# Tail of the last expert block in the MoE phase: where the final pair's transpose of the hidden tile sits among the down-projection matmuls on the tensor engine

A Trainium2 kernel in raw Bass, reviewed for correctness before it was run.

## The reference

~~~python
import math
import jax
import jax.numpy as jnp
from jax import lax
import numpy as np
D_MODEL = 1024
BATCH = 1
SEQ = 256
DEPTH = 2
N_MIXERS = 2
N_EVEN = (DEPTH + 1) // 2
N_ODD = DEPTH // 2
NORM_EPS = 1e-6
RWKV_HEAD_DIM = 64
RWKV_HEADS = D_MODEL // RWKV_HEAD_DIM
LORA_DECAY = 64
LORA_AAA = 64
LORA_MV = 32
LORA_GATE = 160
LNX_EPS = 64e-5
N_SHIFT_MIX = 6
S5_GROUP = 16
S5_GROUPS = D_MODEL // S5_GROUP
S5_STATE = 64
S5_DT_MIN = 1e-3
S5_DT_MAX = 1e-1
S5_EIG_MAX = -1e-4
D_FF = 2816
N_EXPERTS = 8
TOP_K = 2
D_EXPERT = 3584
MOE_BLOCK = 256
kernel_name = 'rwkv7_s5_moe_hybrid'
def rmsnorm(x, g):
    xf = x.astype(jnp.float32)
    y = xf * lax.rsqrt(jnp.mean(xf * xf, axis=-1, keepdims=True) + NORM_EPS)
    return (y * g.astype(jnp.float32)).astype(x.dtype)
def token_shift(x):
    return jnp.pad(x, ((0, 0), (1, 0), (0, 0)))[:, :-1]
def wkv7_scan(r, decay, k, v, a_vec, b_vec):
    bsz, _, nh, nd = r.shape
    def step(state, inp):
        r_t, w_t, k_t, v_t, a_t, b_t = inp
        sa = jnp.einsum('bhij,bhj->bhi', state, a_t)
        state = (state * w_t[:, :, None, :] + sa[..., None] * b_t[:, :, None, :]
                 + v_t[..., None] * k_t[:, :, None, :])
        return state, jnp.einsum('bhij,bhj->bhi', state, r_t)
    seq = tuple(jnp.moveaxis(t.astype(jnp.float32), 1, 0) for t in (r, decay, k, v, a_vec, b_vec))
    s0 = jnp.zeros((bsz, nh, nd, nd), jnp.float32)
    _, y = lax.scan(step, s0, seq)
    return jnp.moveaxis(y, 0, 1)
def rwkv7_time_mix(x, mu, w_rkv, w0, w1, w2, a0, a1, a2, g1, g2, k_k, k_a, r_k,
                   lnx_w, lnx_b, w_o, v_first, v_mix):
    bsz, seqlen, dim = x.shape
    heads = lambda t: t.reshape(bsz, seqlen, RWKV_HEADS, RWKV_HEAD_DIM)
    xx = token_shift(x) - x
    xs = x[None] + xx[None] * mu[:, None, None, :]
    r, k, v = jnp.einsum('sbtc,scd->sbtd', xs[:3], w_rkv)
    xv, xw, xa, xg = xs[2], xs[3], xs[4], xs[5]
    log_w = -jax.nn.softplus(-(w0 + jnp.tanh(xw @ w1) @ w2).astype(jnp.float32)) - 0.5
    decay = jnp.exp(-jnp.exp(log_w))
    if v_mix is None:
        v_first = v
    else:
        v0, v1, v2 = v_mix
        v = v + (v_first - v) * jax.nn.sigmoid(v0 + (xv @ v1) @ v2)
    a = jax.nn.sigmoid(a0 + (xa @ a1) @ a2)
    g = jax.nn.sigmoid(xg @ g1) @ g2
    kk = heads((k * k_k).astype(jnp.float32))
    kk = kk / jnp.maximum(jnp.linalg.norm(kk, axis=-1, keepdims=True), 1e-12)
    k = k * (1.0 + (a - 1.0) * k_a)
    rh, kh, vh, ah = heads(r), heads(k), heads(v), heads(a)
    y = wkv7_scan(rh, heads(decay), kh, vh, -kk, kk * ah)
    mean = jnp.mean(y, axis=-1, keepdims=True)
    var = jnp.mean((y - mean) ** 2, axis=-1, keepdims=True)
    y = (y - mean) * lax.rsqrt(var + LNX_EPS)
    y = (y * lnx_w.reshape(RWKV_HEADS, RWKV_HEAD_DIM).astype(jnp.float32)
         + lnx_b.reshape(RWKV_HEADS, RWKV_HEAD_DIM).astype(jnp.float32))
    bonus = jnp.sum(rh * kh * r_k, axis=-1, keepdims=True) * vh
    y = (y + bonus).reshape(bsz, seqlen, dim).astype(x.dtype)
    return (y * g) @ w_o, v_first
def _complex_scan_combine(earlier, later):
    a1r, a1i, b1r, b1i = earlier
    a2r, a2i, b2r, b2i = later
    return (a2r * a1r - a2i * a1i, a2r * a1i + a2i * a1r,
            a2r * b1r - a2i * b1i + b2r, a2r * b1i + a2i * b1r + b2i)
def s5_mixer(x, lam_re, lam_im, log_step, b_re, b_im, c_re, c_im, d_skip, w_glu, b_glu):
    bsz, seqlen, dim = x.shape
    f32 = jnp.float32
    u = x.astype(f32).reshape(bsz, seqlen, S5_GROUPS, S5_GROUP)
    lr = jnp.minimum(lam_re.astype(f32), S5_EIG_MAX)
    li = lam_im.astype(f32)
    dt = jnp.exp(log_step.astype(f32))[:, None]
    dr, di = lr * dt, li * dt
    abar_re = jnp.exp(dr) * jnp.cos(di)
    abar_im = jnp.exp(dr) * jnp.sin(di)
    num_re = jnp.expm1(dr) * jnp.cos(di) - 2.0 * jnp.sin(0.5 * di) ** 2
    den = lr * lr + li * li
    coef_re = (num_re * lr + abar_im * li) / den
    coef_im = (abar_im * lr - num_re * li) / den
    bre, bim = b_re.astype(f32), b_im.astype(f32)
    bbar_re = coef_re[..., None] * bre - coef_im[..., None] * bim
    bbar_im = coef_re[..., None] * bim + coef_im[..., None] * bre
    bu_re = jnp.einsum('btgc,gpc->btgp', u, bbar_re)
    bu_im = jnp.einsum('btgc,gpc->btgp', u, bbar_im)
    a_shape = (1, seqlen, S5_GROUPS, S5_STATE)
    elems = (jnp.broadcast_to(abar_re, a_shape), jnp.broadcast_to(abar_im, a_shape), bu_re, bu_im)
    _, _, h_re, h_im = lax.associative_scan(_complex_scan_combine, elems, axis=1)
    y = (jnp.einsum('btgp,gcp->btgc', h_re, c_re.astype(f32))
         - jnp.einsum('btgp,gcp->btgc', h_im, c_im.astype(f32)))
    y = y.reshape(bsz, seqlen, dim) + d_skip.astype(f32) * x.astype(f32)
    y = jax.nn.gelu(y).astype(x.dtype)
    z = y @ w_glu + b_glu
    return z[..., :dim] * jax.nn.sigmoid(z[..., dim:])
def swiglu(x, w_gate, w_up, w_down):
    return (jax.nn.silu(x @ w_gate) * (x @ w_up)) @ w_down
def moe_swiglu(x, router, w_gate, w_up, w_down):
    bsz, seqlen, dim = x.shape
    xt = x.reshape(-1, dim)
    n_tok = xt.shape[0]
    logits = (xt @ router).astype(jnp.float32)
    top_val, top_idx = lax.top_k(logits, TOP_K)
    gates = jax.nn.softmax(top_val, axis=-1)
    n_assign = n_tok * TOP_K
    expert_flat = top_idx.reshape(-1)
    token_flat = jnp.arange(n_assign, dtype=jnp.int32) // TOP_K
    gate_flat = gates.reshape(-1)
    order = jnp.argsort(expert_flat)
    exp_sorted = expert_flat[order]
    counts = jnp.bincount(expert_flat, length=N_EXPERTS)
    padded = (counts + MOE_BLOCK - 1) // MOE_BLOCK * MOE_BLOCK
    start = jnp.cumsum(counts) - counts
    pad_end = jnp.cumsum(padded)
    pad_start = pad_end - padded
    dest = pad_start[exp_sorted] + (jnp.arange(n_assign, dtype=jnp.int32) - start[exp_sorted])
    n_blocks = (n_assign + MOE_BLOCK - 1) // MOE_BLOCK + N_EXPERTS
    cap = n_blocks * MOE_BLOCK
    buf_tok = jnp.zeros((cap,), jnp.int32).at[dest].set(token_flat[order])
    buf_gate = jnp.zeros((cap,), jnp.float32).at[dest].set(gate_flat[order])
    block_start = jnp.arange(n_blocks, dtype=jnp.int32) * MOE_BLOCK
    block_expert = jnp.minimum(jnp.searchsorted(pad_end, block_start, side='right'), N_EXPERTS - 1)
    def block_ffn(args):
        tok, gate, e = args
        xb = xt[tok]
        h = jax.nn.silu(xb @ w_gate[e]) * (xb @ w_up[e])
        return (h @ w_down[e]) * gate[:, None].astype(x.dtype)
    out_blocks = lax.map(block_ffn, (buf_tok.reshape(n_blocks, MOE_BLOCK),
                                     buf_gate.reshape(n_blocks, MOE_BLOCK), block_expert))
    y = jnp.zeros_like(xt).at[buf_tok].add(out_blocks.reshape(cap, dim))
    return y.reshape(bsz, seqlen, dim)
def setup_inputs(seed: int = 0) -> dict:
    key = jax.random.key(seed)
    ks = iter(jax.random.split(key, 48))
    nrm = lambda shape, scale: scale * jax.random.normal(next(ks), shape, jnp.float32)
    uni = lambda shape, lo, hi: jax.random.uniform(next(ks), shape, jnp.float32, lo, hi)
    D, H, N = D_MODEL, RWKV_HEADS, RWKV_HEAD_DIM
    G, P, Q = S5_GROUPS, S5_STATE, S5_GROUP
    NE, NO, NR = N_EVEN, N_ODD, N_EVEN - 1
    E, F, FE = N_EXPERTS, D_FF, D_EXPERT
    return {
        'x': nrm((BATCH, SEQ, D), 1.0),
        'norm_mix': 1.0 + nrm((DEPTH, D), 0.02),
        'norm_ffn': 1.0 + nrm((DEPTH, D), 0.02),
        'final_norm': 1.0 + nrm((D,), 0.02),
        'rwkv_mu': uni((NE, N_SHIFT_MIX, D), 0.0, 1.0),
        'rwkv_w_rkv': nrm((NE, 3, D, D), D ** -0.5),
        'rwkv_w0': uni((NE, D), -6.0, -1.0),
        'rwkv_w1': nrm((NE, D, LORA_DECAY), D ** -0.5),
        'rwkv_w2': nrm((NE, LORA_DECAY, D), 0.1 * LORA_DECAY ** -0.5),
        'rwkv_a0': nrm((NE, D), 0.5),
        'rwkv_a1': nrm((NE, D, LORA_AAA), D ** -0.5),
        'rwkv_a2': nrm((NE, LORA_AAA, D), 0.1 * LORA_AAA ** -0.5),
        'rwkv_g1': nrm((NE, D, LORA_GATE), D ** -0.5),
        'rwkv_g2': nrm((NE, LORA_GATE, D), LORA_GATE ** -0.5),
        'rwkv_k_k': 0.85 + nrm((NE, D), 0.05),
        'rwkv_k_a': 1.0 + nrm((NE, D), 0.05),
        'rwkv_r_k': nrm((NE, H, N), 0.1),
        'rwkv_lnx_w': 1.0 + nrm((NE, D), 0.05),
        'rwkv_lnx_b': nrm((NE, D), 0.01),
        'rwkv_w_o': nrm((NE, D, D), D ** -0.5),
        'rwkv_v0': 1.0 + nrm((NR, D), 0.1),
        'rwkv_v1': nrm((NR, D, LORA_MV), D ** -0.5),
        'rwkv_v2': nrm((NR, LORA_MV, D), 0.1 * LORA_MV ** -0.5),
        's5_lam_re': -0.5 + nrm((NO, G, P), 0.01),
        's5_lam_im': jnp.pi * jnp.arange(P, dtype=jnp.float32) + nrm((NO, G, P), 0.01),
        's5_log_step': uni((NO, G), math.log(S5_DT_MIN), math.log(S5_DT_MAX)),
        's5_b_re': nrm((NO, G, P, Q), (2.0 * Q) ** -0.5),
        's5_b_im': nrm((NO, G, P, Q), (2.0 * Q) ** -0.5),
        's5_c_re': nrm((NO, G, Q, P), (2.0 * P) ** -0.5),
        's5_c_im': nrm((NO, G, Q, P), (2.0 * P) ** -0.5),
        's5_d': nrm((NO, D), 1.0),
        's5_w_glu': nrm((NO, D, 2 * D), D ** -0.5),
        's5_b_glu': nrm((NO, 2 * D), 0.01),
        'ffn_gate': nrm((NE, D, F), D ** -0.5),
        'ffn_up': nrm((NE, D, F), D ** -0.5),
        'ffn_down': nrm((NE, F, D), F ** -0.5),
        'moe_router': nrm((NO, D, E), D ** -0.5),
        'moe_gate': nrm((NO, E, D, FE), D ** -0.5),
        'moe_up': nrm((NO, E, D, FE), D ** -0.5),
        'moe_down': nrm((NO, E, FE, D), FE ** -0.5),
    }
def reference(x, norm_mix, norm_ffn, final_norm,
              rwkv_mu, rwkv_w_rkv, rwkv_w0, rwkv_w1, rwkv_w2, rwkv_a0, rwkv_a1, rwkv_a2,
              rwkv_g1, rwkv_g2, rwkv_k_k, rwkv_k_a, rwkv_r_k, rwkv_lnx_w, rwkv_lnx_b, rwkv_w_o,
              rwkv_v0, rwkv_v1, rwkv_v2,
              s5_lam_re, s5_lam_im, s5_log_step, s5_b_re, s5_b_im, s5_c_re, s5_c_im, s5_d,
              s5_w_glu, s5_b_glu,
              ffn_gate, ffn_up, ffn_down,
              moe_router, moe_gate, moe_up, moe_down):
    h = x
    v_first = None
    for i in range(DEPTH):
        j = i // N_MIXERS
        hn = rmsnorm(h, norm_mix[i])
        if i % N_MIXERS == 0:
            v_mix = None if j == 0 else (rwkv_v0[j - 1], rwkv_v1[j - 1], rwkv_v2[j - 1])
            mix, v_first = rwkv7_time_mix(
                hn, rwkv_mu[j], rwkv_w_rkv[j], rwkv_w0[j], rwkv_w1[j], rwkv_w2[j],
                rwkv_a0[j], rwkv_a1[j], rwkv_a2[j], rwkv_g1[j], rwkv_g2[j],
                rwkv_k_k[j], rwkv_k_a[j], rwkv_r_k[j], rwkv_lnx_w[j], rwkv_lnx_b[j],
                rwkv_w_o[j], v_first, v_mix)
        else:
            mix = s5_mixer(hn, s5_lam_re[j], s5_lam_im[j], s5_log_step[j], s5_b_re[j],
                           s5_b_im[j], s5_c_re[j], s5_c_im[j], s5_d[j], s5_w_glu[j], s5_b_glu[j])
        h = h + mix.astype(h.dtype)
        hn = rmsnorm(h, norm_ffn[i])
        if i % 2 == 0:
            ffn = swiglu(hn, ffn_gate[j], ffn_up[j], ffn_down[j])
        else:
            ffn = moe_swiglu(hn, moe_router[j], moe_gate[j], moe_up[j], moe_down[j])
        h = h + ffn.astype(h.dtype)
    return rmsnorm(h, final_norm)
_drawn_inputs = setup_inputs
def setup_inputs(seed=0):
    import zlib
    import numpy as np
    out = dict(_drawn_inputs(seed))
    spreads = {}
    factors = {'final_norm': 3.002,
     'rwkv_w1': 3.835,
     'rwkv_w2': 8.0,
     'rwkv_lnx_b': 3.3,
     's5_lam_re': 6.373,
     's5_c_re': 2.839,
     's5_b_glu': 4.363}
    for name, (base, spread) in spreads.items():
        noise = np.random.default_rng([zlib.crc32(name.encode()), seed]).standard_normal(out[name].shape)
        drawn = base * np.exp(spread * noise) if base else spread * noise
        out[name] = jnp.asarray(drawn.astype(out[name].dtype))
    for name, factor in factors.items():
        out[name] = (out[name] * factor).astype(out[name].dtype)
    return out
~~~

## The kernel before

This version failed with a data race:

~~~text
RaceCondition: Single-core race (core 0)
WRITE(MHH_172) without proper synchronization with prior op READ(MHH_172) which is PE instruction #9160, but this WRITE is only synchronized with PE instructions through #9155.
Prior Instruction I-13474 :  PE Matmult out=[dt.float32@PS_set+1536:[[4096, 128], [1, 512]]] in=[dt.float32r@LOB2_162_set+1536:[[2048, 128], [1, 512]], dt.float32r@MHH_172_set+128:[[256, 128], [1, 128]]] start_tensor_calc=False stop_tensor_calc=False tile_size=(128, 128) tile_position=(0, 0) 
Current Instruction I-3195 : ACT Activation wait:S[ht_ps]>=R[Activation_tmp_3190] out=[dt.float32r@MHH_172_set:[[256, 128], [1, 256]]] in=[dt.float32@PS_set+2048:[[4096, 128], [1, 256]], 0, 1, 0] func=ActivationFunctionType.Copy  update:S[m_hh]++1
~~~

Parts that the change does not touch are left out, as marked.

~~~python
from contextlib import ExitStack
import math
import numpy as np
import concourse.bass as bass
from concourse import mybir
F32 = mybir.dt.float32
I32 = mybir.dt.int32
U32 = mybir.dt.uint32
ALU = mybir.AluOpType
ACT = mybir.ActivationFunctionType
F32R = mybir.dt.float32r
AX_X = mybir.AxisListType.X
P = 128
D = 1024
T = 256
KC = D // P
HEADS, HD = 16, 64
FF, FE, NEXP = 2816, 3584, 8
STATES = 64
CH = 64
NORM_EPS, LNX_EPS = 1e-6, 64e-5
DECAY = math.exp(-0.5)
MAGIC = 1.5 * 2.0 ** 23
TWO_PI = 6.283185
NSQ = 16
NFFN = FF // P
NGLU = 8
NRING = 6
ORDER = (4, 5, 6, 7, 0, 1, 2, 3, *range(8, 16))
NG = 4
STEP = 4
NQ = 4
CHUNKS = T // STEP
FM = FE // P
NP = FM // 2
PAIR_SLOT = (0, 1, 2, 3, 0, 1, 2, 0, 1, 2, 0, 1, 2, 3)
WIDE, NARROW = 3 * D, 2 * D
LEVELS = 6
PARAMS = ["mix0", "mix1", "ffn0", "ffn1", "final", "mu0", "mu1", "mu2", "mu3", "mu4", "mu5", "w0", "a0",
          "k_k", "k_a", "r_k", "ln_w", "ln_b", "s5_d", "glu_a", "glu_b"]
C_ID, C_ONE, C_HEAD, C_M2, C_EYE, C_LVL = 0, 128, 256, 384, 512, 576
C_CUM = C_LVL + LEVELS * CH
C_IOTA = C_CUM + 128
C_TOK = C_IOTA + 128
C_E8 = C_TOK + 256
C_RST = C_E8 + 8
C_HSEL = C_RST + 512
C_END = C_HSEL + 128
SUM = slice(32, 32 + HEADS)
# ... lines 50 to 71 left out
def build(nc, xT, prm_d, con_d, wsq, wffn, wglu, wmoe, lora1_d, lora2_d, s5p_d, s5b_d, s5c_d, rout_d, out_d):
    with ExitStack() as ctx:
# ... lines 74 to 81 left out
        def S(name):
            if name not in names:
                names[name] = ctx.enter_context(nc.semaphore(name))
            return names[name]
        RING = at("RING", [P, NRING, NARROW], F32, 0)
        FRA = at("FRA", [P, 2, NARROW], F32, 0)
        FRB = at("FRB", [P, 2, D], F32, 16)
        WHI = at("WHI", [P, 2, WIDE], F32R, 24)
        WLO = at("WLO", [P, 2, WIDE], F32R, 48)
        GLUW = at("GLUW", [P, NGLU, NARROW], F32, 8)
        HT = at("HT", [P, KC, T], F32, 72)
        CON = at("CON", [P, C_END], F32, 80)
        PRM = at("PRM", [P, len(PARAMS) * KC], F32, off=80 * 1024 + C_END * 4)
        NT_OFF = 80 * 1024 + C_END * 4 + len(PARAMS) * KC * 4
        NT = at("NT", [P, T], F32, off=NT_OFF)
        ROUT = at("ROUT", [P, KC, 8], F32, off=NT_OFF + T * 4)
        RG = (NT_OFF + T * 4 + KC * 8 * 4 + 1023) // 1024
        r = lambda kb: RG + kb
        RR = at("RR", [P, KC, T], F32, r(0))
        KQ = at("KQ", [P, KC, T], F32, r(8))
        VV = at("VV", [P, KC, T], F32, r(16))
        SG = at("SG", [P, KC, T], F32, r(24))
        AG = at("AG", [P, KC, T], F32, r(32))
        KK = at("KK", [P, KC, T], F32, r(40))
        CS = at("CS", [P, KC, T], F32, r(48))
        WD = at("WD", [P, KC, T], F32, r(56))
        XW = at("XW", [P, KC, T], F32, r(48))
        XA = at("XA", [P, KC, T], F32, r(56))
        XK = at("XK", [P, KC, T], F32, r(64))
        XR = at("XR", [P, KC, T], F32, r(72))
        XG = at("XG", [P, KC, T], F32, r(80))
        XV = at("XV", [P, KC, T], F32, r(105))
        XX = at("XX", [P, KC, T], F32, r(88))
        HNP = at("HNP", [P, KC, T + 1], F32, r(96))
        LORA1 = at("LORA1", [P, KC, 288], F32, 48)
        LORA2 = at("LORA2", [P, 3, D], F32, 57)
        TL = at("TL", [P, T], F32, 69)
        NV = at("NV", [P, T], F32, 69)
        TG = at("TG", [P, 2, T], F32, 70)
        KSQ = at("KSQ", [P, KC, T], F32, r(88))
        KAM = at("KAM", [P, KC, T], F32, r(96))
        T3 = at("T3", [P, KC, T], F32, r(80))
        AR = at("AR", [P, KC, 2, 2, 2, CH], F32, r(64))
        WC = at("WC", [P, KC, 4], F32, off=r(116) * 1024)
        DW = at("DW", [P, 2, KC, CH], F32, r(112))
        VT = at("VT", [P, KC, 2, P], F32, r(0))
        KT = at("KTt", [P, KC, 2, P], F32, r(40))
        BT = at("BTt", [P, KC, 2, P], F32, r(48))
        MB = at("MB", [P, 2, NG, 8, CH], F32, r(88))
        MK = at("MK", [P, 2, NG, 8, CH], F32, 32)
        PA = [at(f"PA{n}", [P, 2, 8, 2, CH], F32, o) for n, o in enumerate((48, r(104)))]
        XI = at("XI", [P, NG, 8, CH], F32, r(32))
        ZI = at("ZI", [P, NG, 8, CH], F32, r(8))
        YS = at("YS", [P, NG, 8, CH], F32, r(24))
        LT = [at(f"LT{n}", [P, NG, 8, CH], F32, r(o)) for n, o in enumerate((56, 16))]
        GB = at("GB", [P, 2, KC, CH], F32, r(88))
        SS = at("SS", [P, 3, KC, CH], F32, r(56))
        RGS = at("RGS", [P, KC, 3, CH], F32, r(32))
        YY = at("YY", [P, KC, T], F32, r(16))
        GG = at("GG", [P, KC, T], F32, r(24))
        T1 = at("T1", [P, KC, T], F32, r(40))
        T2 = at("T2", [P, KC, T], F32, r(0))
        COS = at("COS", [P, 2 * NQ, T], F32, r(0))
        SIN = at("SIN", [P, 2 * NQ, T], F32, r(8))
        BD = [at(f"BD{n}", [P, 2, 32, 16], F32, o) for n, o in enumerate((r(0), r(4), r(8)))]
        CD = [at(f"CD{n}", [P, 2, 32, 16], F32, r(o)) for n, o in enumerate((96, 100, 104, 108))]
        BCT = [at(f"BCT{n}", [P, 32, 16], F32, r(o)) for n, o in enumerate((12, 14))]
        CW = at("CW", [P, STEP + 1, 2, 32, 32], F32, r(16))
        BK2 = at("BK2", [P, 2, 32, 32], F32, r(56))
        BK = [CW[:, STEP], CW[:, 0], BK2[:, :, :, :]]
        MAG = at("MAG", [P, 2 * NQ, T], F32, r(16))
        BBT = [at(f"BBT{n}", [P, 2, KC, P], F32, r(o)) for n, o in enumerate((80, 104, 96, 56))]
        TAP = [at(f"TAP{n}", [P, 4, STEP, 32], F32, off=80 * 1024 + o * 4) for n, o in enumerate((C_RST, C_M2))]
        PQ = at("PQ", [P, NQ, 2, T], F32, 0)
        FH = at("FH", [P, KC, T], F32R, r(64))
        FL = at("FL", [P, KC, T], F32R, r(72))
        HNF = at("HNF", [P, KC, T], F32, r(80))
        SA = at("SA", [P, 2, 2, T], F32, r(72))
        SB_ = at("SB", [P, 2, 2, T], F32, r(76))
        HN = at("HN", [P, KC, T], F32, r(64))
        SQB = at("SQB", [P, KC, T], F32, r(88))
        FSG = at("FSG", [P, 2, T], F32, r(88))
        FHF = at("FHF", [P, 2, T], F32, r(90))
        FHH = at("FHH", [P, 2, T], F32R, r(92))
        FHL = at("FHL", [P, 2, T], F32R, r(94))
        GSG = at("GSG", [P, 4, T], F32, r(88))
        GHF = at("GHF", [P, 4, T], F32, r(92))
        SGS = at("SGS", [P, 2, 2, T], F32, r(88))
        SPC = at("SPC", [P, 2, T], F32, r(92))
        SPS = at("SPS", [P, 2, T], F32, r(94))
        SQG = at("SQG", [P, KC, T], F32, r(56))
        S5P = at("S5P", [P, 3, 32], F32, r(112))
        S5T = at("S5T", [P, 21, 32], F32, off=r(112) * 1024 + 384)
        DD = at("DD", [P, KC, 32], F32, off=r(115) * 1024 + 512)
        E32 = at("E32", [P, 32], F32, off=r(115) * 1024 + 384)
        EXA = [at(f"EXA{n}", [P, 2, NARROW], F32, o) for n, o in enumerate((r(0), r(16), r(32), 0))]
        EXB = [at(f"EXB{n}", [P, 2, D], F32, o) for n, o in enumerate((r(48), r(100), 16, r(64)))]
        LOA = [at(f"LOA{n}", [P, 2, NARROW], F32R, o) for n, o in enumerate((r(0), r(16), r(32), 0))]
        LOB = [at(f"LOB{n}", [P, 2, D], F32R, o) for n, o in enumerate((r(48), r(100), 16, r(64)))]
        WH = at("WH", [P, 4, WIDE], F32R, 24)
        SEL = at("SEL", [P, 2, P], F32, r(60))
        SELT = at("SELT", [P, T], F32R, r(61))
        MSG = at("MSG", [P, 2, P], F32, r(62))
        MHF = at("MHF", [P, 2, P], F32, r(63))
        XTOK = at("XTOK", [P, 2, D], F32, r(72))
        XGH = at("XGH", [P, KC, P], F32R, r(80))
        XGL = at("XGL", [P, KC, P], F32R, r(84))
        MHH = at("MHH", [P, 2, P], F32R, r(88))
        MHL = at("MHL", [P, 2, P], F32R, r(89))
        OH = at("OH", [P, D], F32R, r(92))
        OL = at("OL", [P, D], F32R, r(96))
        SQE = at("SQE", [P, KC, T], F32, r(100))
        RT = at("RT", [P, 2, 16, 16], F32, r(109))
        POS = at("POS", [P, 2, 16], F32, r(111))
        GAT = at("GAT", [P, 2, 16], F32, off=r(111) * 1024 + 128)
        GSL = at("GSL", [P, 1], F32, off=r(111) * 1024 + 256)
        GCOL = at("GCOL", [P, 2, 1], F32, off=r(111) * 1024 + 384)
        META = at("META", [1, 24], I32, off=r(111) * 1024 + 416)
        OV = at("OV", [P, 16, 8], F32, off=r(111) * 1024 + 512)
        IDX = at("IDX", [P, 2, 8], U32, r(112))
        PS = ctx.enter_context(nc.psum_tensor("PS", [P, 8, 512], F32))
# ... lines 203 to 219 left out
        def expert_in(part, b, n):
            slot = PAIR_SLOT[n // 2]
            turn = PAIR_SLOT[:n // 2].count(slot) + 1
            return S(f"m{part}_in{slot}"), (b * PAIR_SLOT.count(slot) + turn) * 16
        def slot_before(p):
            return max(x for x in range(p - NP, p) if PAIR_SLOT[x % NP] == PAIR_SLOT[p])
        def after(b, p):
            return (b, p) if p < NP else (b + 1, p - NP)
        ROUNDS = {4: (0, 0), 5: (0, 2), 6: (None, 0), 8: (1, 0), 9: (1, 2), 10: (2, 0), 11: (2, 2), 12: (3, 0), 13: (3, 2)}
        TURNED = (0, 6, 10, 14)
        Y_BANK = (4, 0, 1, 2)
        RG_AT = (None, 0, 2, 1)
        G_BANK = (5, 6, 7, 3)
        W_BANK = (6, 0, 1, 2)
# ... lines 234 to 244 left out
        def _(sp):
# ... lines 246 to 261 left out
            for t in range(NFFN):
                if t < 2:
                    sp.wait_ge(S("used"), 15)
                else:
                    sp.wait_ge(S("f_alo"), 2 * (t - 1))
                sp.dma_start(FRA[:, t % 2, :], wffn[t][:, 0:NARROW]).then_inc(S(f"fa_in{t % 2}"), 16)
# ... lines 268 to 297 left out
            sp.wait_ge(S("meta"), 1)
            last_block = sp.value_load(META[0:1, 0:1], min_val=NEXP - 1, max_val=NEXP + 2)
            with sp.Fori(NEXP - 1, last_block + 1) as b:
                load_block(b, sp.value_load(META[0:1, bass.ds(b + 1, 1)], min_val=0, max_val=NEXP - 1))
            for n, h in enumerate(halves):
# ... lines 303 to 306 left out
        def _(act):
# ... lines 308 to 434 left out
            def round_back(t, x):
                if t in ROUNDS:
                    k, n = ROUNDS[t]
                    if k is None:
                        tap_back(n + x)
                    else:
                        turned_back(k, n + x)
            def between(t):
                if t in (1, 3, 4, 5):
                    n = (1, 3, 4, 5).index(t)
                    if n == 0:
                        act.wait_ge(S("zero"), 2)
                        act.wait_ge(S("c_in"), 32)
                    else:
                        act.wait_ge(S("bb"), 2 + 2 * n)
                    expand(CW[:, n], CD[n], 0)
# ... lines 451 to 520 left out
            def turned(b, p):
                act.wait_ge(S("ht_ps"), b * NP + p + 1)
                act.activation(flat(MHH[:, :, :]), PS[:, 4, 0:2 * P], ACT.Copy).then_inc(S("m_hh"), 1)
            def step(b, p, first, last):
                fresh = first and p == 0
                gate(b, p)
                if p == NP - 1 and not last:
                    gathered(b + 1)
                if p + 2 < NP or not last:
                    hi_a(*after(b, p + 2)[:1], 2 * after(b, p + 2)[1])
                if p == 0 and not first:
                    act.wait_ge(S("m_used"), b * NP)
                    act.activation(OH[:, :], flat(PS[:, 2:4, :]), ACT.Copy, scale=GSL[:, 0:1]).then_inc(S("o_hi"), 1)
                if p + 2 < NP or not last:
                    hi_a(after(b, p + 2)[0], 2 * after(b, p + 2)[1] + 1)
                turned(b, p)
                if p + 1 < NP or not last:
                    if not fresh:
                        act.wait_ge(S("m_used"), b * NP + p)
                    for e in range(2):
                        hi_b(after(b, p + 1)[0], 2 * after(b, p + 1)[1] + e)
                if p == 3:
                    act.wait_ge(S("selt_ps"), b + 1)
                    act.activation(SELT[:, :], PS[:, 7, 0:T], ACT.Copy).then_inc(S("selt"), 1)
            def steps(b, first, last):
                for p in range(NP):
                    step(b, p, first, last)
            hi_a(0, 2)
            hi_a(0, 3)
# ... lines 550 to 555 left out
            act.wait_ge(S("meta"), 1)
            last_block = act.value_load(META[0:1, 0:1], min_val=NEXP - 1, max_val=NEXP + 2)
            with act.Fori(NEXP - 2, last_block) as b:
                steps(b, False, False)
            steps(last_block, False, True)
            act.activation(NT[:, 0:1], ones[:, 0:1], ACT.Sqrt)
            for n in range(2):
# ... lines 563 to 569 left out
        def _(pe):
# ... lines 571 to 590 left out
            def project(m, part, x):
# ... lines 592 to 596 left out
                first = {0: 0, 1: 32, 2: 40}[m]
                products((half(part % 2, 0), half(part % 2, 1)), w, x, "mixed" if part == 0 else None, first)\
                    .then_inc(S("used"), 1)
            def lora_in(x, cols, out):
# ... lines 601 to 739 left out
            def solve(g):
                pe.wait_ge(S("z_sb"), 4 * (LEVELS - 1) + g + 1)
                if g == 0:
                    pe.wait_ge(S("y_sb"), 4 * (LEVELS - 1))
                else:
                    pe.wait_ge(S("ug_act"), g)
                    pe.wait_ge(S("ug_dve"), g)
# ... lines 747 to 751 left out
            def into_states(g):
# ... lines 753 to 772 left out
                for jj in range(2):
                    for c in (1, 2, 3):
                        for hh in range(2):
                            j, n, tok, bank = 2 * g + jj, unit_of(jj, c, hh), rows[c % 2], 2 + (c + 1) % 2
                            if c < 3:
                                pe.matmul(PS[rows[hh], bank, jj * CH:(jj + 1) * CH], ug[tok, g % 2, n, 1, :],
                                          BT[tok, j, c // 2, hh * HD:(hh + 1) * HD], start=True, stop=True)
                            cols = P + (jj if c == 2 else 2 * jj + c // 2) * CH
                            mm = pe.matmul(PS[rows[hh], bank, cols:cols + CH], ug[tok, g % 2, n, 1, :], MB[tok, 1, g, n, :],
                                           start=True, stop=True)
# ... lines 783 to 792 left out
            def own_outputs(g, odd):
# ... lines 794 to 799 left out
                elif g == 2:
                    pe.wait_ge(S("ug_dve"), NG)
                else:
                    pe.wait_ge(S("gb_sb"), NG)
                    pe.wait_ge(S("rg_sb"), 2 * NG)
                for jj in range(2):
                    for c2 in range(2):
                        for hh in range(2):
# ... lines 808 to 812 left out
                            mm = pe.matmul(out, PA[g // 2][tok, g % 2, n, 0, :], MB[tok, 1, g, n, :], start=False, stop=c == 0,
                                           skip_group_check=True)
                mm.then_inc(S("own_odd" if odd else "own"), 1)
            def gates(g):
                bank = G_BANK[g]
                if g == 3:
                    pe.wait_ge(S("padded"), 3)
                pe.wait_ge(*((S("rg_sb"), 2 * NG) if g == 3 else (S("s_sb"), g + 1)))
                for j in (2 * g, 2 * g + 1):
                    out = half(bank, j % 2)
# ... lines 823 to 877 left out
            def sums_of_pair(g):
                pe.wait_ge(*((S("yt_act"), g + 1) if g < 2 else (S("yt_dve"), g - 1)))
                for j in (2 * g, 2 * g + 1):
                    mm = pe.matmul(half(Y_BANK[g], j % 2), head_ones, YY[:, j, :], start=True, stop=True)
# ... lines 882 to 929 left out
            def ffn_gate_up(t):
                pe.wait_ge(S("f_alo"), 2 * t + (2 if t else 1))
                if t >= 3:
                    pe.wait_ge(S("f_mul"), t - 2)
                for h in range(2):
                    if t == 0 and h == 1:
                        pe.wait_ge(S("f_alo"), 2)
                    mm = three(half(t % 3, h), t % 2, h * D, lambda k: FH[:, k, :], lambda k: FL[:, k, :], KC, True, True,
                               t == 0 and h == 0)
                mm.then_inc(S("f_ps"), 1)
            def ffn_down(t):
                pe.wait_ge(S("f_blo"), t + 1)
                pe.wait_ge(S("f_hl"), t + 1)
                for n in range(KC):
                    mm = three(half(4 + n // 2, n % 2), t % 2, NARROW + n * P, lambda k: FHH[:, t % 2, :],
                               lambda k: FHL[:, t % 2, :], 1, t == 0 and n % 2 == 0, True)
                mm.then_inc(S("used"), 1)
            def turn_round(k, n):
# ... lines 948 to 965 left out
            def prepare(t, x):
                if t in ROUNDS:
                    k, n = ROUNDS[t]
                    if k is None:
                        tap_round(n + x)
                    else:
                        turn_round(k, n + x)
            for t in range(NFFN):
# ... lines 974 to 980 left out
            norm(2, SQB)
            by_step = lambda x: x.rearrange("p (n i) -> p n i", i=STEP)
            strip = lambda q: slice(32 * q, 32 * q + 32)
            def drive(part):
                for cc in range(4):
                    c = 4 * part + cc
                    if part == 0 or cc == 0:
                        pe.wait_ge(S("n_out"), 16 + (c + 1 if part == 0 else KC))
                    for m in range(2):
                        for i in range(STEP):
# ... lines 991 to 1039 left out
            for t in range(NGLU):
                if t < 4:
                    mm = glu_part(t, range(4, 8), False)
                else:
                    pe.wait_ge(*glu_in(t))
                    pe.wait_ge(S("g_mul"), t - 3)
                    mm = glu_part(t, range(8), True)
                mm.then_inc(S("glu_used"), 1)
                if t > 0:
                    norm_part(3, SQG, t - 1, t == 1, False)
            norm_part(3, SQG, NGLU - 1, False, True)
            pe.wait_ge(S("n_out"), 32)
            pe.wait_ge(S("rout_in"), 16)
            for b in range(2):
                for k in range(KC):
                    mm = pe.matmul(PS[:, 4, 8 * b:8 * b + 8], HN[:, k, b * P:(b + 1) * P], ROUT[:, k, :],
                                   start=k == 0, stop=k == KC - 1)
                mm.then_inc(S("logits"), 1)
            for b in range(2):
                for k in range(KC):
                    tr = pe.transpose(PS[:, 2 * b + k // 4, k % 4 * P:(k % 4 + 1) * P], HN[:, k, b * P:(b + 1) * P], ident)
                tr.then_inc(S("xt_ps"), 1)
            pe.wait_ge(S("mask"), 1)
            cum = CON[:, C_CUM:C_CUM + P]
            m0, m1 = RT[:, 0, 5, 0:8], RT[:, 1, 5, 0:8]
            pe.matmul(PS[:, 5, 0:8], cum, m0, start=True, stop=True)
            pe.matmul(PS[:, 5, 8:16], ones, m0, start=True, stop=False)
            pe.matmul(PS[:, 5, 8:16], cum, m1, start=False, stop=True)
            pe.matmul(PS[:, 5, 16:24], ones, m0, start=True, stop=False)
            pe.matmul(PS[:, 5, 16:24], ones, m1, start=False, stop=True).then_inc(S("logits"), 1)
            def gate_up(b, p, turn_of=None):
                pe.wait_ge(S("m_alo"), b * FM + 2 * p + 2)
                for k in range(KC):
                    if k == KC // 2 and turn_of:
                        turn(*turn_of)
                    cols = slice(k * T, (k + 1) * T)
                    hi, lo = WH[:, 2 * (p % 2):2 * (p % 2) + 2, cols], LOA[PAIR_SLOT[p]][:, :, cols]
                    for m, (x, w) in enumerate(((XGH, hi), (XGH, lo), (XGL, hi))):
                        mm = pe.matmul(PS[:, p % 2, :], x[:, k, :], w, start=k == 0 and m == 0, stop=k == KC - 1 and m == 2)
                mm.then_inc(S("m_ps2"), 1)
            def turn(b, p):
                pe.wait_ge(S("m_mul"), b * NP + p + 1)
                for e in range(2):
                    tr = pe.transpose(PS[:, 4, e * P:(e + 1) * P], MHF[:, e, :], ident)
                tr.then_inc(S("ht_ps"), 1)
            def down_part(p, e, c, start, stop):
                cols = slice(c * 512, (c + 1) * 512)
                hi, lo = WH[:, (2 * p + e) % 4, NARROW + c * 512:NARROW + (c + 1) * 512], LOB[PAIR_SLOT[p % NP]][:, e, cols]
                for m, (x, w) in enumerate(((MHH, hi), (MHH, lo), (MHL, hi))):
                    mm = pe.matmul(PS[:, 2 + c, :], x[:, e, :], w, start=start and m == 0, stop=stop and m == 2,
                                   skip_group_check=True)
                return mm
            def down(b, p, middle=None):
                pe.wait_ge(S("m_blo"), b * FM + 2 * p + 2)
                pe.wait_ge(S("m_hl"), b * NP + p + 1)
                for e in range(2):
                    if e == 1 and middle:
                        middle()
                    for c in range(2):
                        mm = down_part(p, e, c, p == 0 and e == 0, p % NP == NP - 1 and e == 1)
                mm.then_inc(S("m_used"), 1)
            def gather(b):
                pe.wait_ge(S("sel"), 3 * b + 3)
                for k in range(KC):
                    for n in range(2):
                        mm = pe.matmul(PS[:, 5 + k // 4, k % 4 * P:(k % 4 + 1) * P], XTOK[:, n, k * P:(k + 1) * P],
                                       SEL[:, n, :], start=n == 0, stop=n == 1)
                mm.then_inc(S("xg_ps"), 1)
            def slots_back(b):
                for n in range(2):
                    pe.transpose(PS[:, 7, n * P:(n + 1) * P], SEL[:, n, :], ident)
                for n in range(2):
                    mm = pe.matmul(PS[:, 7, T:T + 1], SEL[:, n, :], GCOL[:, n, :], start=n == 0, stop=n == 1,
                                   skip_group_check=True)
                mm.then_inc(S("selt_ps"), 1)
            def scatter(blocks, part):
                pe.wait_ge(S("o_lo"), blocks)
                if part == 1:
                    pe.wait_ge(S("h_moe"), 2 * blocks + 1)
                for n in range(4 * part, 4 * part + 4):
                    out = half(5 + n // 2 % 2, n % 2)
                    pe.matmul(out, OH[:, n * P:(n + 1) * P], SELT[:, :], start=True, stop=False)
                    mm = pe.matmul(out, OL[:, n * P:(n + 1) * P], SELT[:, :], start=False, stop=True)
                mm.then_inc(S("scat_ps"), 1)
            def block(b, first, last):
                pe.wait_ge(S("xg_lo"), b + 1)
                for p in range(NP):
                    if p > 0:
                        gate_up(b, p, (b, p - 1))
                        if p == 1 and not first:
                            scatter(b, 0)
                        if last and p == NP - 1:
                            down(b, p - 1, lambda: turn(b, NP - 1))
                        else:
                            down(b, p - 1)
                        if p == 1 and not first:
                            scatter(b, 1)
                    elif first:
                        gate_up(b, 0)
                    else:
                        gate_up(b, 0, (b, -1))
                        down(b, -1)
                    if p == 3:
                        slots_back(b)
                    if p == NP - 2 and not last:
                        if not first:
                            pe.wait_ge(S("h_moe"), 2 * b + 2)
                        gather(b + 1)
            pe.wait_ge(S("xt_sb"), 2)
            pe.wait_ge(S("pos"), 1)
            gather(0)
            block(0, True, False)
            for b in range(1, NEXP - 2):
                block(b, False, False)
            pe.wait_ge(S("meta"), 1)
            last_block = pe.value_load(META[0:1, 0:1], min_val=NEXP - 1, max_val=NEXP + 2)
            with pe.Fori(NEXP - 2, last_block) as b:
                block(b, False, False)
            block(last_block, False, True)
            pe.wait_ge(S("m_blo"), last_block * FM + FM)
            pe.wait_ge(S("m_hl"), last_block * NP + NP)
            for c in range(2):
                for e in range(2):
                    mm = down_part(NP - 1, e, c, False, e == 1)
                mm.then_inc(S("end_ps"), 1)
            for part in range(2):
                pe.wait_ge(S("end_lo"), part + 1)
                for n in range(4 * part, 4 * part + 4):
                    out = half((5, 0)[part] + n // 2 % 2, n % 2)
                    pe.matmul(out, OH[:, n * P:(n + 1) * P], SELT[:, :], start=True, stop=False)
                    mm = pe.matmul(out, OL[:, n * P:(n + 1) * P], SELT[:, :], start=False, stop=True)
                mm.then_inc(S("end_sc"), 1)
            pe.wait_ge(S("end_h"), 2)
            norm(4, SQE)
        @block.vector
        def _(dve):
            link = chain(dve, "dve_chain")
            tt, ts, stt = dve.tensor_tensor, dve.tensor_scalar, dve.scalar_tensor_tensor
            banks0, banks4 = flat(PS[:, 0:4, :]), flat(PS[:, 4:8, :])
            def norm(n, gain, dest, between=None, behind=None):
                dve.wait_ge(S("n_sum"), n + 1)
                ts(NT[:, :], norm_sum[n], 1.0 / D, NORM_EPS, ALU.mult, ALU.add).then_inc(S("n_var"), 1)
                if between:
                    between()
                dve.wait_ge(S("n_std"), n + 1)
                link(dve.reciprocal(NT[:, :], NT[:, :]))
                for j in range(KC):
                    stt(dest[:, j, :], HT[:, j, :], prm(gain, j), NT[:, :], ALU.mult, ALU.mult).then_inc(S("n_out"), 1)
                    if behind and j % 2 and j > 1:
                        behind(j // 2 - 1)
                if behind:
                    behind(3)
            dve.sem_inc(S("h_moe"), 2)
            link(dve.memset(HNP[:, :, 0:1], 0.0))
            for n in range(1, 4):
                dve.memset(TG[32 * n:32 * n + 32, 1, :], 0.0).then_inc(S("padded"), 1)
            dve.wait_ge(S("const_in"), 32)
            norm(0, "mix0", HNP[:, :, 1:T + 1])
            for n, h in enumerate(halves):
                dve.wait_ge(S("n_out"), 4 * n + 4)
                tt(XX[:, h, :], HNP[:, h, 0:T], HNP[:, h, 1:T + 1], ALU.subtract).then_inc(S("xx"), 1)
            def mix(m, dest):
                for j in range(KC):
                    if m == 1 and j % 4 == 0:
                        dve.wait_ge(S("xx"), j // 4 + 1)
# ... lines 1205 to 1255 left out
            for g in range(NG):
                pair = slice(2 * g, 2 * g + 2)
                tokens = lambda x: x[:, pair, :].rearrange(by_chunk, t=CH)
                own = lambda x, odd: x[:, pair, :].rearrange("p u (c e t) -> p u c e t", e=2, t=CH)[:, :, :, odd, :]
                last = WC[:, pair, :].rearrange("p u c -> p (u c)").unsqueeze(2).to_broadcast([P, 8, CH])
                dve.wait_ge(S("expd"), 3 * g + 3)
                dve.tensor_copy(WC[:, pair, :], WD[:, pair, :].rearrange("p u (c t) -> p u c t", t=CH)[:, :, :, CH - 1])\
# ... lines 1263 to 1268 left out
                dve.wait_ge(S("hat_part"), 7 * g + 7)
                tt(tokens(SG), tokens(AG), last, ALU.mult)
                tt(tokens(WD), tokens(KQ), last, ALU.mult).then_inc(S("hat"), 1)
            dve.wait_ge(S("kk_ps"), 3)
            dve.wait_ge(S("sq_out"), 12)
            tt(flat(T3[:, :, :]), banks4, flat(VV[:, :, :]), ALU.mult).then_inc(S("kk"), 1)
            causal = CON[:, C_M2:C_M2 + 2 * CH].rearrange("p (k t) -> p k t", k=2).unsqueeze(1).to_broadcast([P, 4, 2, CH])
            eye = CON[:, C_EYE:C_EYE + CH].unsqueeze(1).to_broadcast([P, 8, CH])
            eights = lambda bank: PS[:, bank, :].rearrange("p (a b) -> p a b", b=CH)
            dve.wait_ge(S("used"), 12)
            for g in range(NG):
# ... lines 1280 to 1286 left out
            for n0 in range(4 * LEVELS):
                l, g = n0 // 4, n0 % 4
                bank = 2 + 2 * (n0 % 3)
                if l < LEVELS - 1:
                    dve.wait_ge(S("x_ps"), n0 + 1)
                    tt(XI[:, g], eye if l == 0 else XI[:, g], eights(bank), ALU.add).then_inc(S("x_sb"), 1)
                dve.wait_ge(S("z_ps"), n0 + 1)
                if l > 0:
                    dve.wait_ge(S("z_sb"), n0 - 3)
                tt(ZI[:, g], eye if l == 0 else ZI[:, g], eights(bank + 1), ALU.add).then_inc(S("z_sb"), 1)
            dve.wait_ge(S("dw"), 2)
            for g in range(NG):
# ... lines 1299 to 1351 left out
            def input_low(n):
                pair = slice(2 * n, 2 * n + 2)
                dve.wait_ge(S("f_hi"), n + 1)
                tt(flat(FL[:, pair, :]), flat(HNF[:, pair, :]), flat(FH[:, pair, :]).bitcast(F32), ALU.subtract).then_inc(S("f_lo"), 1)
            norm(1, "ffn0", HNF[:, :, :], lambda: ffn_lo_a(0, 0), input_low)
            ffn_lo_a(0, 1)
            ffn_lo_a(1, 0)
            q = lambda n: S5T[:, n, :]
            lam_re, lam_im = S5P[:, 0, :], S5P[:, 1, :]
            dve.wait_ge(S("s5_in"), 16)
# ... lines 1362 to 1368 left out
            def parameters():
# ... lines 1370 to 1395 left out
                link(tt(q(15), q(15), q(16), ALU.mult))
            coef = lambda n: S5T[:, n, :].unsqueeze(2).to_broadcast([P, 32, 16])
            tok = CON[:, C_TOK + STEP - 1:C_TOK + T:STEP]
            made = [0]
# ... lines 1400 to 1530 left out
            for b in range(2):
                q = lambda n, w=8, b=b: RT[:, b, n, 0:w]
                link(dve.max(q(1), q(0)))
                link(dve.max_index(IDX[:, b, :], q(1), q(0)))
# ... lines 1535 to 1543 left out
            for b in range(2):
                q = lambda n, w=8, b=b: RT[:, b, n, 0:w]
                link(ts(q(8, 1), q(7, 1), 1.0, None, ALU.add))
                link(dve.reciprocal(q(8, 1), q(8, 1)))
# ... lines 1548 to 1552 left out
            for b in range(2):
                q = lambda n, w=8, b=b: RT[:, b, n, 0:w]
                link(stt(q(11), PS[:, 5, 8 * b:8 * b + 8], 1.0, q(5), ALU.add, ALU.mult))
                link(ts(POS[:, b, 0:8], q(11), -1.0, None, ALU.add))
                link(ts(POS[:, b, 8:16], POS[:, b, 0:8], -float(P), None, ALU.add))
            iota = CON[:, C_IOTA:C_IOTA + P]
            def one_hot(col):
                dve.tensor_copy(GCOL[:, :, :], GAT[:, :, bass.ds(col, 1)]).then_inc(S("sel"), 1)
                for n in range(2):
                    ts(SEL[:, n, :], iota, POS[:, n, bass.ds(col, 1)], None, ALU.is_equal).then_inc(S("sel"), 1)
            v = lambda n, w=8: OV[0:1, n, 0:w]
            ts(v(0), PS[0:1, 5, 16:24], float(P), None, ALU.is_gt).then_inc(S("pos"), 1)
            dve.wait_ge(S("pos"), 1)
# ... lines 1566 to 1597 left out
            def add(blocks, part):
                h = halves[part]
                dve.wait_ge(S("scat_ps"), 2 * blocks + 1 + part)
                tt(flat(HT[:, h, :]), flat(HT[:, h, :]), flat(PS[:, 5:7, :]), ALU.add).then_inc(S("h_moe"), 1)
            def step(b, p, first, last):
                product(b, p)
                if p == NP - 1 and not last:
                    gathered(b + 1)
                if p == 1 and not first:
                    add(b, 0)
                more_a, more_b = p + 2 < NP or not last, p + 1 < NP or not last
                if more_a:
                    lo_a(after(b, p + 2)[0], 2 * after(b, p + 2)[1])
# ... lines 1611 to 1620 left out
                if p == 3:
                    dve.wait_ge(S("selt"), b + 1)
                    dve.tensor_copy(GSL[:, :], PS[:, 7, T:T + 1]).then_inc(S("gsl"), 1)
                if p == 4 and not last:
                    dve.wait_ge(S("gsl"), b + 1)
                    if isinstance(b, int):
                        one_hot(b + 1)
                    else:
                        one_hot(dve.value_load(META[0:1, bass.ds(b + 13, 1)], min_val=0, max_val=2 * NEXP - 1))
            def steps(b, first, last):
                for p in range(NP):
                    step(b, p, first, last)
                    if p == 0 and first:
                        blocks_in_order()
# ... lines 1635 to 1640 left out
            dve.wait_ge(S("meta"), 1)
            last_block = dve.value_load(META[0:1, 0:1], min_val=NEXP - 1, max_val=NEXP + 2)
            with dve.Fori(NEXP - 2, last_block) as b:
                steps(b, False, False)
            steps(last_block, False, True)
            for n in range(2):
                dve.wait_ge(S("end_hi"), n + 1)
# ... lines 1648 to 1709 left out
def kernel(**inputs):
    import concourse.bacc as bacc
    from concourse.bass_utils import run_bass_kernel_spmd
    g = {k: np.asarray(v) for k, v in inputs.items()}
    col = lambda v: v.reshape(KC, P).T
    vectors = [g["norm_mix"][0], g["norm_mix"][1], g["norm_ffn"][0], g["norm_ffn"][1], g["final_norm"],
               *g["rwkv_mu"][0], g["rwkv_w0"][0], g["rwkv_a0"][0], g["rwkv_k_k"][0], g["rwkv_k_a"][0],
               g["rwkv_r_k"][0].reshape(D), g["rwkv_lnx_w"][0], g["rwkv_lnx_b"][0], g["s5_d"][0],
               g["s5_b_glu"][0][:D], g["s5_b_glu"][0][D:]]
    def columns(w):
        return w.reshape(KC, P, -1, P).transpose(2, 1, 0, 3).reshape(-1, P, KC * P)
    def ffn_items(gate, up, down):
        return np.concatenate([columns(gate), columns(up), down.reshape(-1, P, D)], axis=2)
    def expert_items(gate, up, down):
        pair = np.stack([columns(gate).reshape(-1, P, KC, P), columns(up).reshape(-1, P, KC, P)], axis=3)
        return np.concatenate([pair.reshape(-1, P, 2 * D), down.reshape(-1, P, D)], axis=2)
    rkvo = np.concatenate([columns(g["rwkv_w_rkv"][0][n]) for n in range(3)] + [columns(g["rwkv_w_o"][0])])
    glu = columns(g["s5_w_glu"][0])
# ... lines 1728 to 1731 left out
    lora2[SUM, 2] = np.arange(HEADS)[:, None] == np.arange(D)[None, :] // HD
    by_state = lambda v: v.reshape(32, P).T
    steps = np.repeat(g["s5_log_step"][0], STATES)
    def by_group(v):
# ... lines 1736 to 1754 left out
    args = [nc.dram_tensor(n, a.shape, F32, kind="ExternalInput").ap() for n, a in arrays.items()]
    out = nc.dram_tensor("out_hT", (P, KC, T), F32, kind="ExternalOutput").ap()
# ... lines 1757 to 1761 left out
~~~

## The change

Each pair of hidden tiles of an expert block is transposed on PE into PSUM bank 4, split by ACT and DVE into the high and low parts MHH and MHL, and then used as the stationary operand of the down projection. In every block, the transpose of pair p runs inside the gate/up matmuls of pair p+1. The last block has no following gate/up, so its final transpose is now issued on its own, after `block(last_block, False, True)` has finished the down projection of the pair before it. The `middle` hook of `down` and its special case in `block` are removed.

~~~diff
--- before.py
+++ after.py
@@ -1088,14 +1088,12 @@
                 for m, (x, w) in enumerate(((MHH, hi), (MHH, lo), (MHL, hi))):
                     mm = pe.matmul(PS[:, 2 + c, :], x[:, e, :], w, start=start and m == 0, stop=stop and m == 2,
                                    skip_group_check=True)
                 return mm
-            def down(b, p, middle=None):
+            def down(b, p):
                 pe.wait_ge(S("m_blo"), b * FM + 2 * p + 2)
                 pe.wait_ge(S("m_hl"), b * NP + p + 1)
                 for e in range(2):
-                    if e == 1 and middle:
-                        middle()
                     for c in range(2):
                         mm = down_part(p, e, c, p == 0 and e == 0, p % NP == NP - 1 and e == 1)
                 mm.then_inc(S("m_used"), 1)
             def gather(b):
@@ -1127,12 +1125,9 @@
                     if p > 0:
                         gate_up(b, p, (b, p - 1))
                         if p == 1 and not first:
                             scatter(b, 0)
-                        if last and p == NP - 1:
-                            down(b, p - 1, lambda: turn(b, NP - 1))
-                        else:
-                            down(b, p - 1)
+                        down(b, p - 1)
                         if p == 1 and not first:
                             scatter(b, 1)
                     elif first:
                         gate_up(b, 0)
@@ -1155,8 +1150,9 @@
             last_block = pe.value_load(META[0:1, 0:1], min_val=NEXP - 1, max_val=NEXP + 2)
             with pe.Fori(NEXP - 2, last_block) as b:
                 block(b, False, False)
             block(last_block, False, True)
+            turn(last_block, NP - 1)
             pe.wait_ge(S("m_blo"), last_block * FM + FM)
             pe.wait_ge(S("m_hl"), last_block * NP + NP)
             for c in range(2):
                 for e in range(2):
~~~

## The check

The check is the build for the chip, then a run in the instruction-level simulator with its race detector on. The run must end, and the outputs must be finite and agree with the reference within bounds. The ways it can end:

A. it passes
B. a data race: two accesses to the same memory (SBUF, PSUM or DRAM) that nothing orders, a PSUM bank conflict among them
C. a semaphore race: a wait that different increments can meet, or an increment or clear that is not ordered with a wait and can change what the wait sees
D. deadlock or hang: instructions wait on each other for ever, whether the build finds the cycle, the simulator stops, or the run times out
E. NaN or inf turns up in an output or on the way
F. wrong values: finite, but they differ from the reference by more than the check allows
G. a read of memory that was never written or still holds another tile's data, or an access out of bounds
H. the build refuses the kernel: no space, an operand or instruction that the hardware rules do not allow, or a check of the builder such as low-precision accumulation
I. the chip stops the program with an error

## The review, before the run

**MHH, the buffer of the reported race.** ACT writes it in `turned`, and its only wait on PE is `act.wait_ge(S("ht_ps"), b * NP + p + 1)`. PE reads it in `down_part`. The write is therefore safe only if the transpose that raises `ht_ps` stands behind every read of the previous pair in PE program order.

The old hook put the transpose between e=0 and e=1. The report fits that exactly. #9155 is the second transpose, and six matmuls follow it: hi, lo, MHL for c=0, then hi, lo, MHL for c=1. #9160 is the lo product of c=1, the last reader of MHH. Its offsets (+128 in MHH, +1536 in LOB2) give e=1, c=1, and slot 2 is `PAIR_SLOT[12]`.

In the new order PE runs `gate_up(b, 13, (b, 12))`, `down(b, 12)`, then `turn(last_block, 13)`. All reads of pair 12 precede the increment. The Trainium skill's TensorE page states that matmuls start and complete in program order, so the increment covers them.

Every other pair already has this order: `turn(b, p-1)` inside `gate_up(b, p)` follows `down(b, p-2)`. Those trips ran before the old failure without a report.

**MHL.** The DVE code is not shown. `down` waits on `m_hl` but not on `m_hh` before it reads both halves, so the low part evidently follows `m_hh`. The DVE write for pair 13 then inherits the same order behind `down(b, 12)`.

**PSUM bank 4.** The final transposes overwrite pair 12's transpose. `down(b, 12)` has already waited `m_hl >= b*14 + 13`, which follows the DVE read of bank 4. ACT's read precedes that through `m_hh`. This is the steady-state protection.

**MHF.** `turn` waits `m_mul >= last_block*14 + 14`, so pair 13's product is complete. The earlier reader, `turn(b, 12)`, sits in the middle of `gate_up(b, 13)`, and the product needs the `m_ps2` raised at the end of that call.

**Counts.** The first block turns pairs 0 to 12, which is 13. Each later block turns -1 to 12, which is 14, and the tail adds one. After `turn(b, p)`, `ht_ps` is `b*14 + p + 1`, ending at `last_block*14 + 14`, the value ACT waits for. `m_used` is still raised once per `down` call, and the tail's `down_part` calls never raised it.

**Deadlock.** `down(b, 12)` needs `m_hl` and `m_blo` for pair 12. ACT's `hi_b` for pair 13 at step 12 waits `m_used >= b*14 + 12`, which is `down(b, 11)` and already issued. ACT step 13 needs `m_ps2` from `gate_up(13)`, DVE forms the product, PE turns, ACT writes MHH, DVE writes MHL, and PE leaves its `m_hl` wait. There is no cycle, and no PE wait before `turn` depends on pair 13's MHH.

**Final accumulation.** The last `down_part` calls use `start=False` on banks 2 and 3, which continue the group opened at p=0. The WH index `(2*13+e)%4 = 2+e` agrees with the p=-1 form. Bank 2 is released by `end_ps` while PE goes on in bank 3, so the banks differ.

**Final scatter.** Part 1 reuses banks 0 and 1. PE has by then waited on `m_mul` for pair 13, so their last readers are done. Part 0 in banks 5 and 6 waits for `end_lo`, raised by DVE after its earlier adds.

**Builder.** `last_block` is the PE register value already used in the neighbouring waits. `turn` is defined in the same scope, and no caller of `middle` is left. Shapes, dtypes and arithmetic are unchanged.

**Least trust.** The hidden tail on ACT and DVE (`end_hi`, `end_lo`, the last norm) was not reached by the failing run. Its visible counterpart on PE is consistent.

A 89%, B 4%, C 1%, D 2%, E 0.5%, F 2%, G 0.5%, H 0.5%, I 0.5%

Forecast: A.

## The result

The version passed the check. It also gave the right result on a Trainium2 chip.

## Why

**MHH, the place the earlier run decides.** The report of the earlier run names one pair of accesses: ACT's write of all 256 columns of MHH against PE matmul #9160. That matmul reads `MHH+128` (e=1) and `LOB2+1536` and writes `PS+1536`, which is bank 3 (c=1). It is the lo product, the second of three.

The numbers fit the old hook. If the second transpose is #9155, the e=1 half of `down` follows as six matmuls, #9156 to #9161. The lo product of c=1 is the fifth of these, #9160. It is also the last matmul that reads MHH, since #9161 reads MHL. LOB2 is slot 2, and `PAIR_SLOT[12]` is 2.

ACT's guard for this write is `act.wait_ge(S("ht_ps"), b * NP + p + 1)`. No other visible wait covers it. The `m_used` wait in step 12 asks for `b * NP + 12`, which `down(b, 11)` already satisfies. Step 13 of the last block has no `m_used` wait, because `p + 1 < NP or not last` is false; in other blocks that wait stands behind `turned`. So everything rests on which PE instructions stand before the transpose that raises `ht_ps`.

In the new order PE issues `down(b, 12)` in full and then `turn(last_block, NP - 1)`. All twelve matmuls that read MHH or MHL for pair 12 stand before the increment. The TensorE page of the Trainium skill says that matmuls start and complete in program order, so an increment on the later transpose covers them. The earlier pairs already had this shape: `turn(b, p - 1)` inside `gate_up(b, p)` comes after `down(b, p - 2)`.

**MHL.** Under the old hook the low part could have been overwritten in the same window, before #9161. The tool reported only the MHH access, so that second race is an inference. In the new order the reads are complete before `ht_ps` rises. DVE's own wait for this write is in left-out lines.

**Bank 4.** The old hook also ran after the `m_hl` wait of `down(b, 12)`, so bank 4 had the same protection before and after the change. The old report shows it only as the source of ACT's write, not as the raced memory.

**Counts.** The first block turns pairs 0 to 12, which is 13. Each of blocks 1 to `last_block` turns pairs -1 to 12, which is 14. The final call adds one: 13 + 14·last_block + 1 = 14·last_block + 14, the value that ACT awaits at p=13. The change moves one increment and neither adds nor drops any. `m_used` is untouched.

**No deadlock.** Before `turn(last_block, 13)`, PE waits in `down(b, 12)` for `m_hl >= b * NP + 13`, which belongs to pair 12. Only after `turn` does it wait for `last_block * NP + NP`, which belongs to pair 13. Had `turn` been put behind that second wait, PE would have waited for a low part that needs the transpose PE had not yet issued (not run).

**Accumulation.** The last `down_part` calls use `start=False`, so they add to the group opened at p=0. The transposes between them and `down(b, 12)` go to bank 4, while the accumulation is in banks 2 and 3.

**Not settled.** The passing run found no fault later in the tail for this input. It does not show every possible `last_block` from 7 to 10. The time lost by no longer hiding the final transpose and split under six matmuls is not shown.

## On a chip

A simulator pass leaves open whether the chip keeps the order that `ht_ps` is taken to prove. Here that rests on the Trainium skill, whose TensorE page has matmuls completing in program order, and on the code, which attaches the increment to the transpose itself. The correct result on the chip agrees with this, though one correct run does not prove the absence of a race.

## The review in hindsight

The review was right. The deciding step was the PE order "`gate_up(b, 13, (b, 12))`, `down(b, 12)`, then `turn(last_block, 13)`", after counting the six matmuls behind #9155 and finding that #9160 was the last reader of MHH. That tied the old report to the hook and showed that the move removes the cause.

At least one statement is firmer than the printed code allows. In the bank 4 paragraph, `m_hl` "follows the DVE read of bank 4" is stated flatly, although the DVE code for the low part is left out. A safer argument was at hand: the old hook also ran after the same `m_hl` wait, so the change leaves bank 4's protection as it was.

The review also did not say under MHH that ACT's `m_used` wait reaches only `down(b, 11)` before the write. It used that number only in the deadlock paragraph. Stated under MHH, it would have shown that this second visible wait does not guard the buffer; the waits in `gate` are in left-out lines.

## What to carry to other kernels

When a single buffer is rewritten on the strength of another engine's semaphore, list every read of the old contents and check that each stands before the instruction that raises it. A producer step pulled forward into the middle of its predecessor's consumer, to gain overlap in a tail, can break this even when all counts still match. In a last trip, check as well which waits of the regular trips drop out under conditions such as `p + 1 < NP or not last`.
